# Mixing layers with attention, convolution, feed-forward, modulation and pooling on 256 tokens

A Trainium2 kernel in Tile, and a series of changes to it. Each change is traced through the code, then its result is given.

The kernel walks a list `items` of weight units (`WUnit`) and plain calls (`Call`). Each unit takes a [128, 1024] weight tile, loaded on `nc.sync` and split into F32R parts `hi` and `lo`, and three of the four hi/lo products with an operand pair (`opA`, `opB` or `z["pool"]`) are accumulated in PSUM, in most units by `mm_half`. Beside the units run generators in `side` (attention heads, layer norm, small statistics), advanced by `step_sides`, and jobs in `bg` (modulation vectors, convolution taps), paid for by credit in `pump`. `G` holds branch outputs and also serves in `attn2` and `z_evac` as scratch for `p`, `pT` and `zz`. Tile adds the waits between accesses in the order in which they are issued, so Python flags such as `z["tr"]` and `z["pv"]` decide which access comes first.

## The inputs

The reference program's inputs, by name, type and shape:

~~~text
x: float32 [1, 256, 2048]
g_mix_pre: float32 [1, 2048]
w_in: float32 [1, 2048, 5120]
b_glu: float32 [1, 2048]
w_dw: float32 [1, 31, 1024]
b_dw: float32 [1, 1024]
ln_conv_g: float32 [1, 1024]
ln_conv_b: float32 [1, 1024]
w_out: float32 [1, 2048, 2048]
g_mix_post: float32 [1, 2048]
g_ffn_pre: float32 [1, 2048]
w_ff1: float32 [1, 2048, 8192]
w_ff2: float32 [1, 8192, 2048]
g_ffn_post: float32 [1, 2048]
c_2: float32 [1, 2048]
ctx_2: float32 [1, 256, 2048]
c_ctx_2: float32 [2048]
ev_mod_w_2: float32 [1, 2048, 6144]
ev_mod_b_2: float32 [1, 6144]
ev_pre_g_2: float32 [1, 2048]
ev_post_g_2: float32 [1, 2048]
ev_w_in_2: float32 [1, 2048, 5120]
ev_q_norm_2: float32 [1, 128]
ev_k_norm_2: float32 [1, 128]
ev_sink_2: float32 [1, 8]
ev_w_out_2: float32 [1, 2048, 2048]
od_mod_w_2: float32 [1, 2048, 6144]
od_mod_b_2: float32 [1, 6144]
od_pre_g_2: float32 [1, 2048]
od_post_g_2: float32 [1, 2048]
od_w_in_2: float32 [1, 2048, 4096]
od_pool_w_2: float32 [1, 4, 512, 512]
od_pool_scale_2: float32 [1, 2048]
od_w_out_2: float32 [1, 2048, 2048]
~~~

## The kernel

This version passes the check below. Parts that the changes do not touch are left out, as marked.

~~~python
import math
from contextlib import ExitStack
import numpy as np
import concourse.bass as bass
import concourse.tile as tile
from concourse import mybir
from concourse._compat import with_exitstack
F32 = mybir.dt.float32
F32R = mybir.dt.float32r
BF16 = mybir.dt.bfloat16
AF = mybir.ActivationFunctionType
OP = mybir.AluOpType
AX = mybir.AxisListType
P = 128
S = 256
KT = 16
DH = 128
SCALE = DH ** -0.5
N_TAPS = 31
PAD = N_TAPS - 1
POOLS = (2, 4, 8, 16)
PCOLS = [
# ... lines 23 to 27 left out
POFF = {}
# ... lines 29 to 32 left out
PTOT = _o
class WUnit:
    def __init__(self, src, pe, post=None, side=None):
        self.src, self.pe, self.post, self.side = src, pe, post, side
class Call:
    def __init__(self, fn, flush=True):
        self.fn, self.flush = fn, flush
@with_exitstack
def tile_net(ctx: ExitStack, tc: tile.TileContext, xT, ctxT, prm, cst, cstb,
# ... lines 42 to 45 left out
    big = ctx.enter_context(tc.tile_pool(name="big", bufs=1))
    wraw = ctx.enter_context(tc.tile_pool(name="wraw", bufs=RAWB))
    wsp = ctx.enter_context(tc.tile_pool(name="wsp", bufs=HLB))
    tp = ctx.enter_context(tc.tile_pool(name="tp", bufs=4))
    sm = ctx.enter_context(tc.tile_pool(name="sm", bufs=2))
    psm = ctx.enter_context(tc.tile_pool(name="psm", bufs=4, space=bass.MemoryType.PSUM))
    pss = ctx.enter_context(tc.tile_pool(name="pss", bufs=2, space=bass.MemoryType.PSUM))
    pst = ctx.enter_context(tc.tile_pool(name="pst", bufs=1, space=bass.MemoryType.PSUM))
    psv = ctx.enter_context(tc.tile_pool(name="psv", bufs=1, space=bass.MemoryType.PSUM))
    drm = ctx.enter_context(tc.tile_pool(name="drm", bufs=1, space=bass.MemoryType.DRAM))
    ctx.enter_context(tc.manual_schedule())
    hT = big.tile([P, KT, S], F32, name="hT")
    G = big.tile([P, KT, S], F32, name="G")
    opA = (big.tile([P, KT, S], F32R, name="Ahi"), big.tile([P, KT, S], F32R, name="Alo"))
    opB = (big.tile([P, KT, S], F32R, name="Bhi"), big.tile([P, KT, S], F32R, name="Blo"))
    prmt = big.tile([P, PTOT], F32, name="prmt")
    cstt = big.tile([P, 128 + 512], F32, name="cstt")
    cstbt = big.tile([P, 128 + 1024], BF16, name="cstbt")
    ones = big.tile([P, P], F32, name="ones")
    eps6 = big.tile([P, 1], F32, name="eps6")
    eps5 = big.tile([P, 1], F32, name="eps5")
    def par(n, i=None, j=None):
        o, e = POFF[n]
        if i is None:
            return prmt[:, o:e]
        return prmt[:, o + i:o + (i + 1 if j is None else j)]
# ... lines 72 to 82 left out
    def bc2(t):
        return t[:, None, :].to_broadcast([P, 2, S])
    def tmp(name="t"):
        return tp.tile([P, 2, S], F32, tag="t", name=name)
# ... lines 87 to 89 left out
    def pump(amount):
        st["credit"] = min(st["credit"] + amount, 4.0)
        while bg and st["credit"] > 0:
            c, f = bg.pop(0)
            st["credit"] -= c
            f()
    def flush_bg():
        while bg:
            bg.pop(0)[1]()
        st["credit"] = 0.0
    def add_side(gen, delay=0):
        side.append([delay, gen])
    def step_sides():
        for s in list(side):
            if s[0] > 0:
                s[0] -= 1
                continue
            try:
                s[0] = next(s[1]) or 0
            except StopIteration:
                side.remove(s)
    def drain_sides():
        while side:
            step_sides()
# ... lines 114 to 116 left out
    def load_to(n):
        while ptr["load"] <= min(n, len(units) - 1):
            i = ptr["load"]
            raws[i] = wraw.tile([P, 1024], F32, tag="raw", name="raw")
            nc.sync.dma_start(raws[i], units[i].src)
            ptr["load"] += 1
    def split_upto(n):
        while ptr["split"] <= min(n, len(units) - 1):
# ... lines 125 to 127 left out
            hi = wsp.tile([P, 1024], F32R, tag="hi", name="hi")
            lo = wsp.tile([P, 1024], F32R, tag="lo", name="lo")
# ... lines 130 to 133 left out
    def rstd_from(acc, name, n=2048.0):
        ps = pst.tile([P, S], F32, tag="st", name="ps_" + name)
        pe.matmul(ps, ones, acc[:, 0], start=True, stop=False)
        pe.matmul(ps, ones, acc[:, 1], start=False, stop=True)
        sd = sm.tile([P, S], F32, tag="sd", name="sd_" + name, bufs=1)
        a.activation(sd, ps, AF.Sqrt, scale=1.0 / n, bias=eps6)
        r = sm.tile([P, S], F32, tag="rstd", name="r_" + name)
        v.reciprocal(r, sd)
        return r
    def split_to(dst, idx, src):
        a.activation(dst[0][:, idx], src, AF.Copy)
        v.tensor_sub(dst[1][:, idx], src, dst[0][:, idx])
    def mm_half(ps, hi, lo, X, k0, first, last, n=8):
        for j in range(n):
            pe.matmul(ps, hi[:, j], X[0][:, k0 + j], start=first and j == 0, stop=False)
            pe.matmul(ps, hi[:, j], X[1][:, k0 + j], start=False, stop=False)
        for j in range(n):
            pe.matmul(ps, lo[:, j], X[0][:, k0 + j], start=False, stop=last and j == n - 1)
    def kn8(t):
        return t.rearrange("p (k n) -> p k n", k=8)
    def gemm_pairs(W, X, tiles, evac, h0=0, ramp=False):
        items = []
        i0 = 0
        if ramp:
            box = {}
            def part(q, h):
                def f(hi, lo):
                    if h == 0:
                        box[q] = psm.tile([P, 2, S], F32, tag="mm", name="mmr")
                    mm_half(box[q][:, 0], kn8(hi), kn8(lo), X, 8 * h, h == 0, h == 1)
                return f
            def fin(q):
                def f():
                    evac(q // 2, box[q][:, 0:1], q % 2)
                return f
            for h in range(2):
                for q in range(4):
                    items.append(WUnit(W[tiles[q], h0 + h], part(q, h), fin(q) if h else None))
            i0 = 2
        for i in range(i0, len(tiles) // 2):
            box2 = {}
            for q in range(2):
                for h in range(2):
                    def f(hi, lo, q=q, h=h, box2=box2):
                        if q == 0 and h == 0:
                            box2["ps"] = psm.tile([P, 2, S], F32, tag="mm", name="mm")
                        mm_half(box2["ps"][:, q], kn8(hi), kn8(lo), X, 8 * h, h == 0, h == 1)
                    def post(i=i, box2=box2):
                        evac(i, box2["ps"], None)
                    items.append(WUnit(W[tiles[2 * i + q], h0 + h], f,
                                       post if (q == 1 and h == 1) else None))
        return items
    def rng(i, q):
        return slice(2 * i, 2 * i + 2) if q is None else slice(2 * i + q, 2 * i + q + 1)
    items = []
    pools = {}
    def open_pool(name):
        def f():
            cm = tc.tile_pool(name=name, bufs=1)
            pools[name] = (cm, cm.__enter__())
        return Call(f, False)
    def close_pool(name):
        def f():
            pools[name][0].__exit__(None, None, None)
        return Call(f, False)
    def pool(name):
        return pools[name][1]
    z = {}
    def start():
# ... lines 203 to 208 left out
        for n, shp in (("V", [P, 2, 1024]), ("hp", [P, 8, PAD + S]), ("y", [P, 8, S])):
            z[n] = p1.tile(shp, F32, name=n)
        v.memset(z["hp"][:, :, 0:PAD], 0.0)
        z["hbg"] = sm.tile([P, 8], F32, tag="hbg", name="hbg", bufs=1)
# ... lines 213 to 219 left out
        acc = sm.tile([P, 2, S], F32, tag="acc", name="acc_x", bufs=1)
# ... lines 221 to 228 left out
    def x_stats():
        acc = z["acc_x"]
        z["rx"] = rstd_from(acc, "x")
        ps = pst.tile([P, 2], F32, tag="st", name="ps_xt")
# ... lines 233 to 235 left out
        z["rxt"] = sm.tile([P, 2], F32, tag="rxt", name="rxt", bufs=1)
        a.activation(z["rxt"], ps, AF.Sqrt, scale=1.0 / 2048.0, bias=eps6)
        v.reciprocal(z["rxt"], z["rxt"])
    def conv_taps(c0):
        hp, y = z["hp"], z["y"]
        wo = POFF["w_dw"][0]
        def tap(c, j):
            def f():
                w = prmt[:, wo + c * N_TAPS + j:wo + c * N_TAPS + j + 1]
                if j == 0:
                    v.tensor_scalar(y[:, c], hp[:, c, 0:S], w, par("b_dw", c), op0=OP.mult, op1=OP.add)
                else:
                    v.scalar_tensor_tensor(y[:, c], hp[:, c, j:j + S], w, y[:, c], op0=OP.mult, op1=OP.add)
            return f
# ... lines 250 to 252 left out
    def u_evac(i, ps, q):
        t = tmp("ut")
        v.tensor_tensor(t, ps, bc2(z["rx"]), op=OP.mult)
        sg = tmp("us")
        a.activation(sg[:, 0], t[:, 1], AF.Tanh, scale=0.5, bias=z["hbg"][:, i:i + 1])
        a.activation(sg[:, 0], sg[:, 0], AF.Copy, scale=0.5, bias=0.5)
        v.scalar_tensor_tensor(z["hp"][:, i, PAD:], t[:, 0], par("b_glu", i), sg[:, 0], op0=OP.add, op1=OP.mult)
        if i % 2 == 1:
            conv_taps(i - 1)
    def v_units(blk):
        box = {}
        res = []
        for u in range(8):
            def f(hi, lo, u=u):
                if u == 0:
                    box["ps"] = [psm.tile([P, 512], F32, tag="mm", name="mmv") for _ in range(2)]
                h3, l3 = (t.rearrange("p (k n) -> p k n", k=2) for t in (hi, lo))
                for j in range(2):
                    k = 2 * u + j
                    for t in range(2):
                        sl = slice(t * P, (t + 1) * P)
                        ps = box["ps"][t]
                        pe.matmul(ps, opA[0][:, k, sl], h3[:, j], start=k == 0, stop=False)
                        pe.matmul(ps, opA[0][:, k, sl], l3[:, j], start=False, stop=False)
                        pe.matmul(ps, opA[1][:, k, sl], h3[:, j], start=False, stop=k == KT - 1)
            def post():
                for t in range(2):
                    a.activation(z["V"][:, t, blk * 512:(blk + 1) * 512], box["ps"][t], AF.Copy,
                                 scale=z["rxt"][:, t:t + 1])
                if blk == 1:
                    z["v1"] = True
            res.append(WUnit(w_v[blk, u], f, post if u == 7 else None))
        return res
    def attn1(h, q, k, hh):
        slope = 2.0 ** (-(h + 1))
        sc = pss.tile([P, 2, S], F32, tag="sc", name="sc")
# ... lines 289 to 292 left out
        m = sm.tile([P, 4], F32, tag="m", name="m", bufs=4)
# ... lines 294 to 304 left out
        pt = pst.tile([P, 3, P], F32, tag="st", name="pt")
# ... lines 306 to 313 left out
        V = z["V"]
        pv = psv.tile([P, S], F32, tag="pv", name="pv")
# ... lines 316 to 320 left out
    def qk_evac(i, ps, q):
        pr, isk = i // 2, i % 2
        t = pool("p1").tile([P, 2, S], F32, tag="k" if isk else "q", name="qk", bufs=2)
# ... lines 324 to 334 left out
    def ln_conv():
        y = z["y"]
        sq = z["hp"]
        def tree(src, acc):
            v.tensor_add(acc, src[:, 0:2], src[:, 2:4])
            v.tensor_add(acc, acc, src[:, 4:6])
            v.tensor_add(acc, acc, src[:, 6:8])
        def ssum(acc):
            ps = pst.tile([P, S], F32, tag="st", name="ps_ln")
            pe.matmul(ps, ones, acc[:, 0], start=True, stop=False)
            pe.matmul(ps, ones, acc[:, 1], start=False, stop=True)
            return ps
        acc = sm.tile([P, 2, S], F32, tag="acc", name="lna", bufs=1)
        tree(y, acc)
        yield 0
        ps = ssum(acc)
        mu = sm.tile([P, S], F32, tag="sd", name="mu", bufs=1)
        a.activation(mu, ps, AF.Copy, scale=1.0 / 1024.0)
        v.tensor_sub(y, y, mu[:, None, :].to_broadcast([P, 8, S]))
        sqv = sq.rearrange("p a b -> p (a b)")[:, 0:8 * S].rearrange("p (a b) -> p a b", a=8)
        a.activation(sqv, y, AF.Square)
        acc2 = sm.tile([P, 2, S], F32, tag="acc", name="lnb", bufs=1)
        tree(sqv, acc2)
        yield 0
        ps = ssum(acc2)
        sd = sm.tile([P, S], F32, tag="sd", name="sdl", bufs=1)
        a.activation(sd, ps, AF.Sqrt, scale=1.0 / 1024.0, bias=eps5)
        r = sm.tile([P, S], F32, tag="rstd", name="rl")
        v.reciprocal(r, sd)
        v.tensor_mul(y, y, r[:, None, :].to_broadcast([P, 8, S]))
        for j in range(4):
            for c in (2 * j, 2 * j + 1):
                a.activation(y[:, c], y[:, c], AF.Identity, scale=par("ln_g", c), bias=par("ln_b", c))
            th = tmp("lth")
            yj = y[:, 2 * j:2 * j + 2]
            a.activation(th, yj, AF.Tanh, scale=0.5)
            v.scalar_tensor_tensor(yj, th, 1.0, yj, op0=OP.add, op1=OP.mult)
            a.activation(opB[0][:, 8 + 2 * j:10 + 2 * j], yj, AF.Copy, scale=0.5)
            v.scalar_tensor_tensor(opB[1][:, 8 + 2 * j:10 + 2 * j], yj, 0.5,
                                   opB[0][:, 8 + 2 * j:10 + 2 * j], op0=OP.mult, op1=OP.subtract)
        z["ln"] = True
    def out_half_units(h):
        res = []
        for i in range(8):
            box = {}
            for q in range(2):
                def f(hi, lo, q=q, box=box):
                    if q == 0:
                        box["ps"] = psm.tile([P, 2, S], F32, tag="mm", name="mmo")
                    mm_half(box["ps"][:, q], kn8(hi), kn8(lo), opB, 8 * h, True, True)
                def post(i=i, box=box):
                    Gi = G[:, 2 * i:2 * i + 2]
                    if h == 0:
                        a.activation(Gi, box["ps"], AF.Copy)
                    else:
                        v.tensor_add(Gi, Gi, box["ps"])
                        post_sq(i, Gi, Gi, par("g_mix_post"))
                res.append(WUnit(w_out[2 * i + q, h], f, post if q == 1 else None))
        return res
    def post_sq(i, src, dst, g, q=None):
        if i == 0 and not q:
            z["acc"] = sm.tile([P, 2, S], F32, tag="acc", name="acc", bufs=1)
        if q is None:
            if i == 0:
                a.activation(z["acc"], src, AF.Square)
            else:
                t = tmp("sq")
                a.activation(t, src, AF.Square)
                v.tensor_add(z["acc"], z["acc"], t)
            for j in range(2):
                a.activation(dst[:, j], src[:, j], AF.Copy, scale=g[:, 2 * i + j:2 * i + j + 1])
        else:
            if i == 0:
                a.activation(z["acc"][:, q], src[:, 0], AF.Square)
            else:
                t = tmp("sq")
                a.activation(t[:, 0], src[:, 0], AF.Square)
                v.tensor_add(z["acc"][:, q], z["acc"][:, q], t[:, 0])
            a.activation(dst[:, 0], src[:, 0], AF.Copy, scale=g[:, 2 * i + q:2 * i + q + 1])
# ... lines 414 to 426 left out
    def h_stats():
        acc = sm.tile([P, 2, S], F32, tag="acc", name="acc_h", bufs=1)
        v.tensor_add(acc, G[:, 0:2], G[:, 2:4])
        for j in range(2, 8):
            v.tensor_add(acc, acc, G[:, 2 * j:2 * j + 2])
        z["rh"] = rstd_from(acc, "h")
    def rate(x):
        return Call(lambda: st.update(rate=x), False)
    items.append(open_pool("p1"))
    items.append(Call(start, False))
    items.append(rate(1.15))
    u_tiles = [t for i in range(8) for t in (i, 8 + i)]
    uu = gemm_pairs(w_in[16:32], opA, u_tiles, u_evac)
    items += uu[:2] + [Call(x_stats, False)] + uu[2:]
    items += v_units(0)
    qk_tiles = [t for i in range(4) for t in (2 * i, 2 * i + 1, 8 + 2 * i, 9 + 2 * i)]
    items += gemm_pairs(w_in[0:16], opA, qk_tiles, qk_evac)
    items += v_units(1)
    half0 = out_half_units(0)
    def start_ln():
        drain_sides()
        bg.append((1.0, lambda: add_side(ln_conv())))
    items.append(Call(start_ln))
    items += half0
    def end_ln():
        flush_bg()
        drain_sides()
    items.append(Call(end_ln))
    items += out_half_units(1)
    items.append(Call(mix_post))
    items.append(close_pool("p1"))
    mods = {}
    def silu_cols(name, dst):
        t = sm.tile([P, 16], F32, tag="sc16", name="sc16")
        a.activation(t, par(name), AF.Tanh, scale=0.5)
        v.scalar_tensor_tensor(dst, t, 1.0, par(name), op0=OP.add, op1=OP.mult)
        v.tensor_scalar(dst, dst, 0.5, None, op0=OP.mult)
    def mod_jobs(W, grp, who, pname, key, mbn, nbuf):
        hold = {}
        seq = [(b, k) for b in range(2) for k in range(KT)]
        def load(n):
            if n < len(seq):
                b, k = seq[n]
                t = pool(pname).tile([P, 1024], F32, tag="mraw", name="mraw", bufs=nbuf)
                o = grp * 2048 + b * 1024
                nc.sync.dma_start(t, W[k * P:(k + 1) * P, o:o + 1024])
                hold[n] = t
        def unit(n):
            def f():
                b, k = seq[n]
                if n == 0:
                    for w in who:
                        mods[key, w, grp] = big.tile([P, 16], F32, name=f"mc_{key}_{w}_{grp}")
                    for q in range(nbuf):
                        load(q)
                t = hold.pop(n)
                for w in who:
                    if k == 0:
                        hold[w] = pool(pname).tile([P, 1024], F32, tag="macc" + w, name="macc")
                    ac = hold[w]
                    s = z["silu_" + w][:, k:k + 1]
                    if k == 0:
                        v.tensor_scalar(ac, t, s, None, op0=OP.mult)
                    else:
                        v.scalar_tensor_tensor(ac, t, s, ac, op0=OP.mult, op1=OP.add)
                load(n + nbuf)
                if k == KT - 1:
                    for w in who:
                        add_side(fin(w, b, hold[w]), 1)
            return f
        def fin(w, b, ac):
            ps = pst.tile([P, 512], F32, tag="st", name="ps_mod")
            for q in range(2):
                pe.matmul(ps[32 * q:32 * q + 32, :], ones[:, 0:32], ac[:, 512 * q:512 * q + 512],
                          start=True, stop=True)
            row = tp.tile([P, 512], F32, tag="t", name="mrow")
            a.activation(row[0:64], ps[0:64], AF.Copy)
            d = drm.tile([2, 512], F32, name=f"md_{key}_{w}_{grp}_{b}")
            nc.gpsimd.dma_start(d, row[0:64:32, :])
            col = mods[key, w, grp]
            nc.gpsimd.dma_start(col[:, 8 * b:8 * b + 8], d.rearrange("a (b p) -> p (a b)", p=P))
            if b == 1:
                yield 3
                v.tensor_add(col, col, par(mbn, 16 * grp, 16 * grp + 16))
            yield 0
        cost = 1.22 * len(who)
        for n in range(len(seq)):
            bg.append((cost, unit(n)))
    items.append(open_pool("pf"))
    def ffn_start():
        for n, w in (("c", "x"), ("cc", "c")):
            z["silu_" + w] = big.tile([P, 16], F32, name="silu_" + w)
            silu_cols(n, z["silu_" + w])
        mod_jobs(ev_mod, 0, "xc", "pf", "ev", "ev_mb", 3)
        mod_jobs(ev_mod, 1, "xc", "pf", "ev", "ev_mb", 3)
        mod_jobs(ev_mod, 2, "x", "pf", "ev", "ev_mb", 3)
        mod_jobs(od_mod, 0, "x", "pf", "od", "od_mb", 3)
    def ff1_evac(i, ps, q):
        sl = rng(i, q)
        n = 2 if q is None else 1
        y = tmp("fy")
        rb = z["rh"][:, None, :].to_broadcast([P, n, S])
        v.scalar_tensor_tensor(y[:, 0:n], ps, 0.0, rb, op0=OP.max, op1=OP.mult)
        s = tmp("fs")
        a.activation(s[:, 0:n], y[:, 0:n], AF.Square)
        a.activation(opB[0][:, sl], s[:, 0:n], AF.Copy)
        v.tensor_sub(opB[1][:, sl], s[:, 0:n], opB[0][:, sl])
    def ff2_evac(Q):
        def f(i, ps, q):
            Gi = G[:, 2 * i:2 * i + 2]
            if Q == 0:
                a.activation(Gi, ps, AF.Copy)
            else:
                v.tensor_add(Gi, Gi, ps)
                if Q == 3:
                    post_sq(i, Gi, Gi, par("g_ffn_post"))
        return f
    def ctx_prep():
        def ld(j):
            t = pool("pf").tile([P, 2, S], F32, tag="cx", name="cx", bufs=2)
            nc.sync.dma_start(t, ctxT[:, 2 * j:2 * j + 2])
            return t
        def sq(j):
            def f():
                t = ld(j)
                if j == 0:
                    z["acc_c"] = sm.tile([P, 2, S], F32, tag="acc", name="acc_c", bufs=1)
                    a.activation(z["acc_c"], t, AF.Square)
                else:
                    s = tmp("sqc")
                    a.activation(s, t, AF.Square)
                    v.tensor_add(z["acc_c"], z["acc_c"], s)
                if j == 7:
                    add_side(fin(), 2)
            return f
        def fin():
            z["rc"] = rstd_from(z["acc_c"], "c")
            yield 0
        def nrm(j):
            def f():
                t = ld(j)
                if j == 0:
                    drain_sides()
                    z["gsc"] = sm.tile([P, 16], F32, tag="gsc", name="gsc", bufs=1)
                    v.scalar_tensor_tensor(z["gsc"], mods["ev", "c", 1], 1.0, par("ev_pre"), op0=OP.add, op1=OP.mult)
                v.tensor_tensor(t, t, bc2(z["rc"]), op=OP.mult)
                mod_split(opA, j, t, z["gsc"], mods["ev", "c", 0])
            return f
        for j in range(8):
            bg.append((0.6, sq(j)))
        for j in range(4):
            bg.append((2.0, lambda: None))
        for j in range(8):
            bg.append((1.3, nrm(j)))
    def mod_split(dst, j, t, gs, sh):
        f = tmp("ms")
        for q in range(2):
            k = 2 * j + q
            a.activation(f[:, q], t[:, q], AF.Identity, scale=gs[:, k:k + 1], bias=sh[:, k:k + 1])
        split_to(dst, slice(2 * j, 2 * j + 2), f)
    items.append(Call(ffn_start))
    items.append(rate(1.05))
    for Q in range(4):
        f1 = gemm_pairs(w_ff1, opA, list(range(16 * Q, 16 * Q + 16)), ff1_evac, ramp=Q == 0)
        if Q == 0:
            f1 = f1[:4] + [Call(h_stats, False)] + f1[4:]
        items += f1
        f2 = gemm_pairs(w_ff2, opB, list(range(16)), ff2_evac(Q), h0=2 * Q)
        if Q == 3:
            items.append(Call(lambda: ctx_prep()))
        items += f2
    def rope(dst, src, n=2):
        cb = cosT[:, None, :].to_broadcast([P, n, S])
        t1 = tmp("rt1")
        v.tensor_tensor(t1[:, 0:n], src, cb, op=OP.mult)
        t2 = tmp("rt2")
        h = 64
        v.tensor_tensor(t2[0:h, 0:n], src[h:P], sinT[h:P, None, :].to_broadcast([h, n, S]), op=OP.mult)
        v.tensor_tensor(t2[h:P, 0:n], src[0:h], sinT[0:h, None, :].to_broadcast([h, n, S]), op=OP.mult)
        v.tensor_add(dst, t1[:, 0:n], t2[:, 0:n])
    def knorm(dst, ps):
        a.activation(dst, ps, AF.Copy)
        sq = pool("pe").tile([P, 2, S], F32, tag="sq1", name="ksq")
        a.activation(sq, ps, AF.Square)
        yield 0
        p2 = pst.tile([P, 2, S], F32, tag="st", name="ps_k")
        pe.matmul(p2.rearrange("p a b -> p (a b)"), ones, sq.rearrange("p a b -> p (a b)"), start=True, stop=True)
        a.activation(sq, p2, AF.Sqrt, scale=1.0 / DH, bias=eps6)
        v.reciprocal(sq, sq)
        v.scalar_tensor_tensor(dst, dst, par("kn"), sq, op0=OP.mult, op1=OP.mult)
    def kc_evac(i, ps, q):
        K = z["K"]
        if i == 0:
            add_side(knorm(K[:, 0:2, S:2 * S], ps), 0)
        else:
            a.activation(K[:, 2:4, S:2 * S], ps, AF.Copy)
    def kx_evac(i, ps, q):
        K = z["K"]
        if i == 0:
            def g():
                t = pool("pe").tile([P, 2, S], F32, tag="q", name="kn", bufs=2)
                for y in knorm(t, ps):
                    yield y
                rope(K[:, 0:2, 0:S], t)
# ... lines 631 to 635 left out
    def ffn_post_jobs():
        r = rstd_from(z["acc"], "ffn")
        acc = z["acc_e"] = sm.tile([P, 2, S], F32, tag="acc", name="acc_e", bufs=1)
# ... lines 639 to 641 left out
        gs = z["gsx"] = sm.tile([P, 16], F32, tag="gsx", name="gsx", bufs=1)
        v.scalar_tensor_tensor(gs, mods["ev", "x", 1], 1.0, par("ev_pre"), op0=OP.add, op1=OP.mult)
        fx = z["fx"] = sm.tile([P, 16], F32, tag="fx", name="fx", bufs=1)
# ... lines 645 to 656 left out
    def x_operand(j, r, gs, sh):
        sl = slice(2 * j, 2 * j + 2)
        t = tmp("xo")
        v.tensor_tensor(t, hT[:, sl], bc2(r), op=OP.mult)
        mod_split(opB, j, t, gs, sh)
    def ev_start():
        flush_bg()
        drain_sides()
        p2 = pool("pe")
        z["K"] = p2.tile([P, 4, 2 * S], F32, name="K")
        z["V2"] = p2.tile([P, 4, 512], F32, name="V2")
        z["tr"] = z["pv"] = 0
        z["sink8"] = sm.tile([P, 8], F32, tag="sink8", name="sink8", bufs=1)
        v.tensor_scalar(z["sink8"], par("sink"), 1.0 / SCALE, None, op0=OP.mult)
        ffn_post_jobs()
    def ev_operand():
        for j in range(8):
            x_operand(j, z["re"], z["gsx"], mods["ev", "x", 0])
    def v2_units():
        box = {}
        res = []
        for u in range(8):
            def f(hi, lo, u=u):
                if u == 0:
                    box["ps"] = [psm.tile([P, 512], F32, tag="mm", name="mmv") for _ in range(4)]
                h3, l3 = (t.rearrange("p (k n) -> p k n", k=2) for t in (hi, lo))
                for j in range(2):
                    k = 2 * u + j
                    for t in range(4):
                        X = opB if t < 2 else opA
                        sl = slice((t % 2) * P, (t % 2 + 1) * P)
                        ps = box["ps"][t]
                        pe.matmul(ps, X[0][:, k, sl], h3[:, j], start=k == 0, stop=False)
                        pe.matmul(ps, X[0][:, k, sl], l3[:, j], start=False, stop=False)
                        pe.matmul(ps, X[1][:, k, sl], h3[:, j], start=False, stop=k == KT - 1)
            def post():
                for t in range(4):
                    a.activation(z["V2"][:, t], box["ps"][t], AF.Copy)
            res.append(WUnit(ev_v[u], f, post if u == 7 else None))
        return res
    def q_evac(i):
        def f(_, ps, q):
            t = tmp("qr")
            rot = pool("pe").tile([P, 2, S], F32, tag="q", name="q", bufs=2)
            if i < 4:
                sq = pool("pe").tile([P, 2, S], F32, tag="sq1", name="qsq")
                a.activation(sq, ps, AF.Square)
                a.activation(t, ps, AF.Copy, scale=par("qn"))
                add_side(q_stats(i, sq, rot), 0)
            else:
                a.activation(t, ps, AF.Copy)
                for hh in range(2):
                    add_side(attn2(2 * i + hh, rot, hh, None), 1 + 3 * hh)
            rope(rot, t)
        return f
    def q_stats(i, sq, rot):
        ps = psv.tile([P, 4], F32, tag="pv", name="ps_q")
        for hh in range(2):
            for t in range(2):
                pe.matmul(ps[:, 2 * hh + t:2 * hh + t + 1], sq[:, hh, t * P:(t + 1) * P], ones[:, 0:1],
                          start=True, stop=True)
        rq = sm.tile([P, 4], F32, tag="rq", name="rq", bufs=3)
        a.activation(rq, ps, AF.Sqrt, scale=1.0 / DH, bias=eps6)
        v.reciprocal(rq, rq)
        v.tensor_scalar(rq, rq, SCALE, None, op0=OP.mult)
        for hh in range(2):
            add_side(attn2(2 * i + hh, rot, hh, rq[:, 2 * hh:2 * hh + 2]), 3 * hh)
        yield 0
    def z_evac(i):
        def f(_, ps, q):
            th = tmp("zt")
            a.activation(th, ps, AF.Tanh, scale=0.5)
            while z["pv"] < 2 * i - 2:
                step_sides()
            zz = G[:, 12 + 2 * (i % 2):14 + 2 * (i % 2)]
            v.scalar_tensor_tensor(zz, th, 1.0, ps, op0=OP.add, op1=OP.mult)
            z["zz", i] = zz
        return f
    def attn2(h, qt, hh, rq):
        isB = h >= 8
        kv = h // 4
        K, V = z["K"], z["V2"]
        while z["tr"] < h - 1:
            yield 0
        m = sm.tile([P, 6], F32, tag="m2", name="m2", bufs=4)
        scs = []
        for t in range(2):
            sc = pss.tile([P, 2 * S], F32, tag="sc", name="sc2")
            scs.append(sc)
            pe.matmul(sc, qt[:, hh, t * P:(t + 1) * P], K[:, kv], start=True, stop=not isB)
            if isB:
                pe.matmul(sc[:, 0:S], identb, wmask[:, t], start=False, stop=True)
            v.tensor_reduce(m[:, t:t + 1], sc, axis=AX.X, op=OP.max)
        if isB:
            v.tensor_scalar(m[:, 0:2], m[:, 0:2], z["sink8"][:, h - 8:h - 7], -SCALE, op0=OP.max, op1=OP.mult)
            a.activation(m[:, 4:6], m[:, 0:2], AF.Exp, bias=par("sink", h - 8))
        else:
            v.scalar_tensor_tensor(m[:, 0:2], m[:, 0:2], -1.0, rq, op0=OP.mult, op1=OP.mult)
        pb = 4 * (h % 2)
        p = G[:, pb:pb + 4].rearrange("p (t c) s -> p t (c s)", t=2)
        for t in range(2):
            a.activation(p[:, t], scs[t], AF.Exp, scale=SCALE if isB else rq[:, t:t + 1],
                         bias=m[:, t:t + 1], accum_out=m[:, 2 + t:3 + t])
        yield 0
        if isB:
            v.tensor_add(m[:, 2:4], m[:, 2:4], m[:, 4:6])
        v.tensor_scalar(m[:, 2:4], m[:, 2:4], 2.0, None, op0=OP.mult)
        v.reciprocal(m[:, 2:4], m[:, 2:4])
        for t in range(2):
            v.tensor_scalar(p[:, t], p[:, t], m[:, 2 + t:3 + t], None, op0=OP.mult)
        yield 1
        while z["pv"] < h:
            yield 0
        pT = G[:, 8:12]
        for t in range(2):
            pt = pst.tile([P, 4, P], F32, tag="st", name="pt2")
# ... lines 773 to 775 left out
            if t == 0:
                yield 0
        z["tr"] = h + 1
        yield 0
        while ("zz", h // 2) not in z:
            yield 0
        pv = psv.tile([P, S], F32, tag="pv", name="pv2")
        for c in range(4):
            pe.matmul(pv, V[:, c, kv * P:(kv + 1) * P], pT[:, c], start=c == 0, stop=c == 3)
        z["pv"] = h + 1
        y = tmp("y")
        v.tensor_mul(y[:, 0], pv, z["zz", h // 2][:, h % 2])
        split_to(opA, h, y[:, 0])
    def res_evac(gname):
        def f(i, ps, q):
            post_sq(i, ps, G[:, rng(i, q)], z[gname], q)
        return f
    items.append(Call(lambda: (flush_bg(), drain_sides())))
    items.append(close_pool("pf"))
    items.append(open_pool("pe"))
    items.append(Call(ev_start))
    items.append(rate(0.0))
    kc = gemm_pairs(ev_in[16:20], opA, [0, 1, 2, 3], kc_evac)
    items += kc[:4] + [Call(ev_operand, False)] + kc[4:]
    def ev_mods():
        mod_jobs(od_mod, 1, "x", "pe", "od", "od_mb", 2)
        mod_jobs(od_mod, 2, "x", "pe", "od", "od_mb", 2)
    items.append(Call(ev_mods))
    items.append(rate(0.75))
    items += gemm_pairs(ev_in[16:20], opB, [0, 1, 2, 3], kx_evac)
    items += v2_units()
    def qz(kind, i):
        base = 2 * i + (0 if kind == "q" else 20)
        return gemm_pairs(ev_in, opB, [base, base + 1], (q_evac if kind == "q" else z_evac)(i))
    items += qz("q", 0)
    for i in range(8):
        if i < 7:
            items += qz("q", i + 1)
        items += qz("z", i)
    evo = gemm_pairs(ev_out, opA, list(range(16)), res_evac("fx"), ramp=True)
    items += evo[:4] + [Call(drain_sides)] + evo[4:]
    def od_start():
        flush_bg()
        drain_sides()
        r = rstd_from(z["acc"], "evo")
        acc = sm.tile([P, 2, S], F32, tag="acc", name="acc_o", bufs=1)
# ... lines 822 to 824 left out
        gs = sm.tile([P, 16], F32, tag="gsx", name="gso", bufs=1)
        v.scalar_tensor_tensor(gs, mods["od", "x", 1], 1.0, par("od_pre"), op0=OP.add, op1=OP.mult)
        for j in range(8):
            x_operand(j, ro, gs, mods["od", "x", 0])
        fx = z["fo"] = sm.tile([P, 16], F32, tag="fx", name="fo", bufs=1)
        v.tensor_mul(fx, mods["od", "x", 2], par("od_post"))
        z["hps"] = sm.tile([P, 16], F32, tag="hps", name="hps", bufs=1)
        v.tensor_scalar(z["hps"], par("pool_scale"), 0.5, None, op0=OP.mult)
    W_U = 8 + S + 8
    def od_bufs():
        p3 = pool("po")
        z["up"] = [p3.tile([P, 4, W_U], F32, name=f"up{i}") for i in range(1)]
        z["s1"] = [p3.tile([P, 4, W_U], F32, name=f"s1{i}") for i in range(2)]
        for t in z["up"]:
            v.memset(t[:, :, 0:8], 0.0)
            v.memset(t[:, :, 8 + S:], 0.0)
        z["cnt"] = p3.tile([P, 4, S], F32, name="cnt")
        nc.gpsimd.dma_start(z["cnt"], cnt)
    def u3_evac(g):
        def f(i, ps, q):
            up = z["up"][0]
            n0 = 2 * i if q is None else 2 * i + q
            n = 2 if q is None else 1
            a.activation(up[:, n0:n0 + n, 8:8 + S], ps, AF.Copy)
            if (q is None and i == 1) or (i == 1 and q == 1):
                windows(g)
        return f
    def windows(g):
        up = z["up"][0]
        w = POOLS[g]
        A, B = z["s1"]
        L = 8 + S + 8
        v.tensor_add(A[:, :, 1:L], up[:, :, 0:L - 1], up[:, :, 1:L])
        cur, other = A, B
        lo, hi, sz = 1, L, 2
        while sz < w:
            d = sz // 2
            v.tensor_add(other[:, :, lo + d:hi - d], cur[:, :, lo:hi - 2 * d], cur[:, :, lo + 2 * d:hi])
            lo, hi = lo + d, hi - d
            cur, other = other, cur
            sz *= 2
        cb = z["cnt"][:, g:g + 1].to_broadcast([P, 4, S])
        v.tensor_tensor(other[:, :, 8:8 + S], cur[:, :, 8:8 + S], cb, op=OP.mult)
        v.tensor_sub(cur[:, :, 8:8 + S], other[:, :, 8:8 + S], up[:, :, 8:8 + S])
        ph = pool("po").tile([P, 4, S], F32R, tag="ph", name="ph")
        pl = pool("po").tile([P, 4, S], F32R, tag="pl", name="pl")
        a.activation(ph, cur[:, :, 8:8 + S], AF.Copy)
        v.tensor_sub(pl, cur[:, :, 8:8 + S], ph)
        z["pool"] = (ph, pl)
    def g3_evac(g):
        def f(i, ps, q):
            th = tmp("gt")
            a.activation(th, ps, AF.Tanh, scale=0.5)
            zz = pool("po").tile([P, 2, S], F32, tag="gz", name="gz", bufs=2)
            v.scalar_tensor_tensor(zz, th, 1.0, ps, op0=OP.add, op1=OP.mult)
            z["gz", g, i] = zz
        return f
    def pool_units(g):
        res = []
        for i in range(2):
            box = {}
            def f(hi, lo, box=box):
                h4, l4 = (t.rearrange("p (n k m) -> p n k m", n=2, k=4) for t in (hi, lo))
                ps = box["ps"] = psm.tile([P, 2, S], F32, tag="mm", name="mmp")
                for q in range(2):
                    mm_half(ps[:, q], h4[:, q], l4[:, q], z["pool"], 0, True, True, n=4)
            def post(i=i, box=box):
                ps = box["ps"]
                y = tmp("py")
                for q in range(2):
                    n = 4 * g + 2 * i + q
                    v.scalar_tensor_tensor(y[:, q], ps[:, q], z["hps"][:, n:n + 1], z["gz", g, i][:, q],
                                           op0=OP.mult, op1=OP.mult)
                split_to(opA, slice(4 * g + 2 * i, 4 * g + 2 * i + 2), y)
            res.append(WUnit(od_pool[g, i], f, post))
        return res
    items.append(Call(od_start))
    items.append(close_pool("pe"))
    items.append(open_pool("po"))
    items.append(Call(od_bufs))
    for g in range(4):
        items += gemm_pairs(od_in, opB, list(range(4 * g, 4 * g + 4)), u3_evac(g), ramp=g == 0)
        items += gemm_pairs(od_in, opB, list(range(16 + 4 * g, 20 + 4 * g)), g3_evac(g))
        items += pool_units(g)
    items += gemm_pairs(od_out, opA, list(range(16)), res_evac("fo"), ramp=True)
    def final():
        r = rstd_from(z["acc"], "fin")
        for j in range(8):
            sl = slice(2 * j, 2 * j + 2)
            t = tmp("fo")
            v.tensor_tensor(t, G[:, sl], bc2(r), op=OP.mult)
            v.tensor_add(hT[:, sl], hT[:, sl], t)
            nc.sync.dma_start(out[:, sl], hT[:, sl])
    items.append(Call(final))
    items.append(close_pool("po"))
    units.extend(it for it in items if isinstance(it, WUnit))
    deferred = []
    def run_deferred():
        while deferred:
            deferred.pop(0)()
    n = 0
# ... lines 926 to 942 left out
def _feat(t):
    return np.ascontiguousarray(t.reshape(S, KT, P).transpose(2, 1, 0))
def _stat(w, k=8):
    K, N = w.shape
    return np.ascontiguousarray(
        w.reshape(K // (k * P), k, P, N // P, P).transpose(3, 0, 2, 1, 4)).reshape(N // P, K // (k * P), P, k * P)
def _mov(w):
    K, N = w.shape
    return np.ascontiguousarray(
        w.reshape(8, 2, P, N // 512, 512).transpose(3, 0, 2, 1, 4)).reshape(N // 512, 8, P, 1024)
def _cols(t):
    return t.reshape(-1, P).T
def _constants():
    import ml_dtypes
    pos = np.arange(S)
    inv = np.float32(10000.0) ** (-np.arange(32, dtype=np.float32) / np.float32(32))
    ang = np.concatenate([(pos // 64).astype(np.float32)[:, None] * inv,
                          (pos % 64).astype(np.float32)[:, None] * inv], axis=-1).astype(np.float32)
    cos, sin = np.cos(ang).T, np.sin(ang).T
    cst = np.concatenate([np.eye(P), np.concatenate([cos, cos]), np.concatenate([sin, -sin])], axis=1)
    q = np.arange(S).reshape(2, P)[:, :, None]
    k = np.arange(S)[None, None, :]
    nd = np.where(k <= q, -(q - k), -1e30).transpose(1, 0, 2).reshape(P, 2 * S)
    wm = np.where(np.abs(k - q) <= 128, 0.0, -1e30).transpose(1, 0, 2).reshape(P, 2 * S)
    cstb = np.concatenate([np.eye(P), nd, wm], axis=1)
    t = np.arange(S)
    cnt = np.stack([1.0 / (np.clip(t + w // 2, 0, S) - np.clip(t - w // 2, 0, S)) for w in POOLS])
    cnt = np.broadcast_to(cnt.astype(np.float32)[None], (P, 4, S))
    return (np.ascontiguousarray(cst.astype(np.float32)), np.ascontiguousarray(cstb.astype(ml_dtypes.bfloat16)),
            np.ascontiguousarray(cnt))
def kernel(**inputs):
    import concourse.bacc as _bacc
    from concourse.bass_utils import run_bass_kernel_spmd as _run
    w = {k: np.asarray(t) for k, t in inputs.items()}
    f = {
        "g_mix_pre": _cols(w["g_mix_pre"]), "b_glu": _cols(w["b_glu"]), "b_dw": _cols(w["b_dw"]),
        "ln_g": _cols(w["ln_conv_g"]), "ln_b": _cols(w["ln_conv_b"]), "g_mix_post": _cols(w["g_mix_post"]),
        "g_ffn_pre": _cols(w["g_ffn_pre"]), "g_ffn_post": _cols(w["g_ffn_post"]),
        "ev_pre": _cols(w["ev_pre_g_2"]), "ev_post": _cols(w["ev_post_g_2"]),
        "ev_mb": _cols(w["ev_mod_b_2"]), "od_mb": _cols(w["od_mod_b_2"]),
        "od_pre": _cols(w["od_pre_g_2"]), "od_post": _cols(w["od_post_g_2"]),
        "pool_scale": _cols(w["od_pool_scale_2"]), "c": _cols(w["c_2"]), "cc": _cols(w["c_ctx_2"]),
        "qn": _cols(w["ev_q_norm_2"]), "kn": _cols(w["ev_k_norm_2"]),
# ... lines 986 to 1005 left out
    args = [nc.dram_tensor(f"in_{n}", t.shape, mybir.dt.from_np(t.dtype), kind="ExternalInput").ap()
            for n, t in arrays.items()]
    args.append(nc.dram_tensor("out_y", (P, KT, S), F32, kind="ExternalOutput").ap())
# ... lines 1009 to 1014 left out
~~~

## The check

Each version is built for the chip and then run in the instruction-level simulator with its race detector on. The run must end, and the outputs must be finite and agree with the reference within bounds. A version can fail by a data race (a PSUM bank conflict among them), a semaphore race, a deadlock, NaN or inf, wrong values, a read of memory that it has not written, or a refusal by the build. The simulator fills memory that was never written with NaN and refuses most reads of bytes that still belong to an earlier tile. Tile gives a tile its slot at its first write; tiles of one tag take their slots in the order in which the code first writes them, while other ready work may be reordered; a deadlock over slots is found when the kernel is built.

## Change 1, to the kernel above

~~~diff
--- before.py
+++ after.py
@@ -462,14 +462,14 @@
         v.scalar_tensor_tensor(dst, t, 1.0, par(name), op0=OP.add, op1=OP.mult)
         v.tensor_scalar(dst, dst, 0.5, None, op0=OP.mult)
     def mod_jobs(W, grp, who, pname, key, mbn, nbuf):
-        hold = {}
+        hold, jobs = {}, []
         seq = [(b, k) for b in range(2) for k in range(KT)]
         def load(n):
             if n < len(seq):
                 b, k = seq[n]
                 t = pool(pname).tile([P, 1024], F32, tag="mraw", name="mraw", bufs=nbuf)
                 o = grp * 2048 + b * 1024
-                nc.sync.dma_start(t, W[k * P:(k + 1) * P, o:o + 1024])
+                nc.gpsimd.dma_start(t, W[k * P:(k + 1) * P, o:o + 1024])
                 hold[n] = t
         def unit(n):
             def f():
@@ -482,7 +482,7 @@
                 t = hold.pop(n)
                 for w in who:
                     if k == 0:
-                        hold[w] = pool(pname).tile([P, 1024], F32, tag="macc" + w, name="macc")
+                        hold[w] = pool(pname).tile([P, 1024], F32, tag="macc" + w, name="macc", bufs=2 if pname == "pf" else 1)
                     ac = hold[w]
                     s = z["silu_" + w][:, k:k + 1]
                     if k == 0:
@@ -492,7 +492,7 @@
                 load(n + nbuf)
                 if k == KT - 1:
                     for w in who:
-                        add_side(fin(w, b, hold[w]), 1)
+                        add_side(fin(w, b, hold[w]), 6)
             return f
         def fin(w, b, ac):
             ps = pst.tile([P, 512], F32, tag="st", name="ps_mod")
@@ -511,16 +511,15 @@
             yield 0
         cost = 1.22 * len(who)
         for n in range(len(seq)):
-            bg.append((cost, unit(n)))
+            jobs.append((cost, unit(n)))
+        return jobs
     items.append(open_pool("pf"))
     def ffn_start():
         for n, w in (("c", "x"), ("cc", "c")):
             z["silu_" + w] = big.tile([P, 16], F32, name="silu_" + w)
             silu_cols(n, z["silu_" + w])
-        mod_jobs(ev_mod, 0, "xc", "pf", "ev", "ev_mb", 3)
-        mod_jobs(ev_mod, 1, "xc", "pf", "ev", "ev_mb", 3)
-        mod_jobs(ev_mod, 2, "x", "pf", "ev", "ev_mb", 3)
-        mod_jobs(od_mod, 0, "x", "pf", "od", "od_mb", 3)
+        for g, w in ((0, "xc"), (1, "xc"), (2, "x")):
+            bg.extend(mod_jobs(ev_mod, g, w, "pf", "ev", "ev_mb", 3))
     def ff1_evac(i, ps, q):
         sl = rng(i, q)
         n = 2 if q is None else 1
@@ -533,13 +532,13 @@
         v.tensor_sub(opB[1][:, sl], s[:, 0:n], opB[0][:, sl])
     def ff2_evac(Q):
         def f(i, ps, q):
-            Gi = G[:, 2 * i:2 * i + 2]
+            Gi = G[:, rng(i, q)]
             if Q == 0:
                 a.activation(Gi, ps, AF.Copy)
             else:
                 v.tensor_add(Gi, Gi, ps)
                 if Q == 3:
-                    post_sq(i, Gi, Gi, par("g_ffn_post"))
+                    post_sq(i, Gi, Gi, par("g_ffn_post"), q)
         return f
     def ctx_prep():
         def ld(j):
@@ -585,13 +584,13 @@
             a.activation(f[:, q], t[:, q], AF.Identity, scale=gs[:, k:k + 1], bias=sh[:, k:k + 1])
         split_to(dst, slice(2 * j, 2 * j + 2), f)
     items.append(Call(ffn_start))
-    items.append(rate(1.05))
+    items.append(rate(0.85))
     for Q in range(4):
         f1 = gemm_pairs(w_ff1, opA, list(range(16 * Q, 16 * Q + 16)), ff1_evac, ramp=Q == 0)
         if Q == 0:
             f1 = f1[:4] + [Call(h_stats, False)] + f1[4:]
         items += f1
-        f2 = gemm_pairs(w_ff2, opB, list(range(16)), ff2_evac(Q), h0=2 * Q)
+        f2 = gemm_pairs(w_ff2, opB, list(range(16)), ff2_evac(Q), h0=2 * Q, ramp=True)
         if Q == 3:
             items.append(Call(lambda: ctx_prep()))
         items += f2
@@ -798,10 +797,10 @@
     kc = gemm_pairs(ev_in[16:20], opA, [0, 1, 2, 3], kc_evac)
     items += kc[:4] + [Call(ev_operand, False)] + kc[4:]
     def ev_mods():
-        mod_jobs(od_mod, 1, "x", "pe", "od", "od_mb", 2)
-        mod_jobs(od_mod, 2, "x", "pe", "od", "od_mb", 2)
+        for g in range(2):
+            bg.extend(mod_jobs(od_mod, g, "x", "pe", "od", "od_mb", 2))
     items.append(Call(ev_mods))
-    items.append(rate(0.75))
+    items.append(rate(0.8))
     items += gemm_pairs(ev_in[16:20], opB, [0, 1, 2, 3], kx_evac)
     items += v2_units()
     def qz(kind, i):
@@ -826,20 +825,20 @@
         v.scalar_tensor_tensor(gs, mods["od", "x", 1], 1.0, par("od_pre"), op0=OP.add, op1=OP.mult)
         for j in range(8):
             x_operand(j, ro, gs, mods["od", "x", 0])
-        fx = z["fo"] = sm.tile([P, 16], F32, tag="fx", name="fo", bufs=1)
-        v.tensor_mul(fx, mods["od", "x", 2], par("od_post"))
         z["hps"] = sm.tile([P, 16], F32, tag="hps", name="hps", bufs=1)
         v.tensor_scalar(z["hps"], par("pool_scale"), 0.5, None, op0=OP.mult)
     W_U = 8 + S + 8
     def od_bufs():
         p3 = pool("po")
         z["up"] = [p3.tile([P, 4, W_U], F32, name=f"up{i}") for i in range(1)]
-        z["s1"] = [p3.tile([P, 4, W_U], F32, name=f"s1{i}") for i in range(2)]
+        Gf = G.rearrange("p a b -> p (a b)")
+        z["s1"] = [Gf[:, i * 4 * W_U:(i + 1) * 4 * W_U].rearrange("p (a b) -> p a b", a=4) for i in range(2)]
         for t in z["up"]:
             v.memset(t[:, :, 0:8], 0.0)
             v.memset(t[:, :, 8 + S:], 0.0)
         z["cnt"] = p3.tile([P, 4, S], F32, name="cnt")
         nc.gpsimd.dma_start(z["cnt"], cnt)
+        bg.extend(mod_jobs(od_mod, 2, "x", "po", "od", "od_mb", 2))
     def u3_evac(g):
         def f(i, ps, q):
             up = z["up"][0]
@@ -902,11 +901,18 @@
     items.append(close_pool("pe"))
     items.append(open_pool("po"))
     items.append(Call(od_bufs))
+    items.append(rate(0.7))
     for g in range(4):
         items += gemm_pairs(od_in, opB, list(range(4 * g, 4 * g + 4)), u3_evac(g), ramp=g == 0)
         items += gemm_pairs(od_in, opB, list(range(16 + 4 * g, 20 + 4 * g)), g3_evac(g))
         items += pool_units(g)
-    items += gemm_pairs(od_out, opA, list(range(16)), res_evac("fo"), ramp=True)
+    def od_gate():
+        flush_bg()
+        drain_sides()
+        fx = z["fo"] = sm.tile([P, 16], F32, tag="fx", name="fo", bufs=1)
+        v.tensor_mul(fx, mods["od", "x", 2], par("od_post"))
+    oo = gemm_pairs(od_out, opA, list(range(16)), res_evac("fo"), ramp=True)
+    items += oo[:2] + [Call(od_gate, False)] + oo[2:]
     def final():
         r = rstd_from(z["acc"], "fin")
         for j in range(8):
~~~

The change moves modulation loads to `nc.gpsimd`, delays `fin`, shifts the `od_mod` groups later, ramps the second FFN product and places `z["s1"]` in `G`. Two things are to be checked: whether each `macc` slot in `pe` and `po` can be released by `fin` before the next accumulator's first write without a cycle, and whether no live value of `G` overlaps the `windows` scratch.

`ev_mods` and `od_bufs` queue the `pe` and `po` jobs after the last FFN product, so those `macc` slots are not yet in play where this version stops. `z["s1"]` takes 2 × 4 × 272 = 2176 of `G`'s 4096 elements per partition, and every `windows` call stands between `od_start` and the `res_evac("fo")` writes. What decides is the single `"acc"` slot of `sm`.

The modulation jobs cost 64 × 2.44 + 32 × 1.22 = 195.2. Credit starts at its cap of 4.0, so the first unit adds nothing, and then grows at `rate(0.85)`: 195.25 at the second unit of the last `f2`, so `sq(0)` writes `acc_c`; 198.65 at the sixth, short of the 199.4 that `sq(7)` needs. The ramp's fifth unit already evacuates, and `post_sq` first writes the new `acc` with a ScalarE `Square`.

That `Square` waits for `acc_c`, which is freed after `rstd_from(z["acc_c"])`, queued by `sq(7)`. The `Square`s of `sq(5)` to `sq(7)` stand behind it, since `tc.manual_schedule()` keeps each engine's instructions in the order in which the kernel wrote them. Unread tiles fill both `"cx"` slots, so the next load waits too. The circle is closed.

Verdict: it deadlocks.

Result: the version deadlocked.

~~~text
DeadlockException: Deadlock detected!
Tile cx_11847 (needed by I-11848, InstDMACopy from kernel.py::546) is waiting for a slot of tag 'cx' (without tag= or offset=, a tile's tag is its name) of pool 'pf' (bufs=2); all of that tag's slots are held by cx_11804, cx_11842.
Tile acc_11801 (needed by I-11802, InstActivation from kernel.py::408) is waiting for a slot of tag 'acc' (without tag= or offset=, a tile's tag is its name) of pool 'sm' (bufs=1); all of that tag's slots are held by acc_c_11656.
If the tiles on a line above must be live at the same time, raise bufs= for their tag or give some of them another tag.
  line 1015, in kernel: with tile.TileContext(nc) as tc:
~~~

## Change 2, to the kernel above

~~~diff
--- before.py
+++ after.py
@@ -736,8 +736,6 @@
         isB = h >= 8
         kv = h // 4
         K, V = z["K"], z["V2"]
-        while z["tr"] < h - 1:
-            yield 0
         m = sm.tile([P, 6], F32, tag="m2", name="m2", bufs=4)
         scs = []
         for t in range(2):
~~~

The change removes the loop in `attn2` that yields while `z["tr"]` is below `h - 1`, before the scores are computed. Two things are to be checked: whether head `h - 2` has issued its transposes of `p` before head `h` writes the same four slices of `G`, and whether the four `"m2"` slots and two `"sc"` slots suffice for all heads then in flight without a cycle of waits.

`pb = 4 * (h % 2)` gives heads 1 and 3 the same `G[:, 4:8]`. Head 1 holds at `while z["pv"] < h` until head 0 has issued `pv`, which needs `("zz", 0)`. It then transposes block 0, yields, and transposes block 1 one step later. In `items` the four units of `qz("q", 1)` precede the four of `qz("z", 0)`.

From the evacuation of `qz("q", 1)`, `q_stats(1)` takes one step and the delay of 3 takes three, so head 3 issues its `Exp` on the fifth. With sides stepped alongside the units, four steps pass before `z_evac(0)`; head 1's block 0 comes on the fifth and block 1 on the sixth. The removed loop held head 3 for `z["tr"]` 2, set after block 1. Tile keeps the issued order, so block 1 transposes head 3's exponentials: finite, but wrong.

Both `"sc"` tiles are last read by `Exp` before the first `yield`, and `m` in the next step with no wait between. Heads of a pair start three steps apart, so the slots come back without a cycle.

Verdict: it gives wrong values.

Result: the version gave wrong values.

~~~text
output 0 (1, 256, 2048): relative error 6.751e-01 (under 2e-2 is asked for); farthest at (0, 227, 1624): -13.485615730285645 for 89.53356170654297
~~~

## Change 3, to the kernel above

~~~diff
--- before.py
+++ after.py
@@ -726,8 +726,6 @@
         def f(_, ps, q):
             th = tmp("zt")
             a.activation(th, ps, AF.Tanh, scale=0.5)
-            while z["pv"] < 2 * i - 2:
-                step_sides()
             zz = G[:, 12 + 2 * (i % 2):14 + 2 * (i % 2)]
             v.scalar_tensor_tensor(zz, th, 1.0, ps, op0=OP.add, op1=OP.mult)
             z["zz", i] = zz
~~~

The change removes the loop in `z_evac` that calls `step_sides()` while `z["pv"]` is below `2 * i - 2`, before `zz` is written. Two things are to be checked: whether heads `2 * i - 4` and `2 * i - 3` have issued their reads of the same `zz` slices of `G` before the new write, and whether `split_to` has filled `opA` for heads 0 to 7 before the first four `evo` units read it.

`zz` is `G[:, 12 + 2 * (i % 2):14 + 2 * (i % 2)]`, so `z_evac(i)` overwrites what heads `2 * i - 4` and `2 * i - 3` read in `v.tensor_mul(y[:, 0], pv, ...)`. Once `("zz", i - 2)` is set, the first head, its transposes already done, multiplies on the next step. The second starts its transposes in that step, ends them in the following one and multiplies on the third. The next even head is then free to transpose, well inside the eight units up to its own `zz`.

Between `z_evac(i - 2)` and `z_evac(i)` lie four groups of four units, 16 in all, or 12 for `i` 7. Sides are stepped alongside them, so three steps have long passed, `z["pv"]` has reached `2 * i - 2`, and Tile orders the write after the issued reads.

The first four `evo` units are the ramp's `h` 0 and read `opA` slices 0 to 7. Head 7 finishes three steps after `z_evac(3)`, and 28 units follow before `evo`. Slices 8 to 15 are read after `Call(drain_sides)`.

Verdict: it passes the check.

Result: the version passed the check.
